# Seven-product block scheme extended from the MLP down projection to most of the up projection, with partial sums kept in DRAM and added by DMA

A Trainium2 kernel in Tile, reviewed for correctness before it was run.

## The reference

~~~python
import math
import jax
import jax.numpy as jnp
from jax import lax
import numpy as np
D_MODEL = 1024
BATCH = 1
SEQ = 512
DEPTH = 2
ROPE_THETA = 10000.0
NORM_EPS = 1e-6
Q_BLOCK = 128
NEG_INF = -1e30
N_BRANCHES = 3
DIFF_HEADS = 4
DIFF_HEAD_DIM = 64
DIFF_V_DIM = 2 * DIFF_HEAD_DIM
DIFF_WIDTH = DIFF_HEADS * DIFF_V_DIM
DIL_PATTERNS = ((128, 1), (512, 4), (2048, 16))
DIL_HEADS = 4
DIL_HEAD_DIM = 64
DIL_WIDTH = DIL_HEADS * DIL_HEAD_DIM
MLA_HEADS = 8
MLA_NOPE_DIM = 64
MLA_ROPE_DIM = 32
MLA_V_DIM = 64
MLA_Q_LORA = 768
MLA_KV_LORA = 256
MLA_WIDTH = MLA_HEADS * MLA_V_DIM
MLP_HIDDEN = 4 * D_MODEL
IN_COLS = (2 * DIFF_HEADS * 2 * DIFF_HEAD_DIM + DIFF_WIDTH
           + len(DIL_PATTERNS) * 3 * DIL_HEADS * DIL_HEAD_DIM
           + MLA_Q_LORA + MLA_KV_LORA + MLA_ROPE_DIM
           + N_BRANCHES * D_MODEL)
kernel_name = "hybrid_gated_diff_dilated_mla_encoder"
def _in_layout():
    segs = [("diff_q", DIFF_HEADS * 2 * DIFF_HEAD_DIM),
            ("diff_k", DIFF_HEADS * 2 * DIFF_HEAD_DIM),
            ("diff_v", DIFF_WIDTH)]
    for g in range(len(DIL_PATTERNS)):
        for t in ("q", "k", "v"):
            segs.append(("dil%d_%s" % (g, t), DIL_HEADS * DIL_HEAD_DIM))
    segs += [("mla_cq", MLA_Q_LORA), ("mla_ckv", MLA_KV_LORA), ("mla_kr", MLA_ROPE_DIM)]
    segs += [("gate%d" % i, D_MODEL) for i in range(N_BRANCHES)]
    layout, off = {}, 0
    for name, w in segs:
        layout[name] = (off, off + w)
        off += w
    return layout
def _rmsnorm(x, g):
    x32 = x.astype(jnp.float32)
    y = x32 * lax.rsqrt(jnp.mean(x32 * x32, axis=-1, keepdims=True) + NORM_EPS)
    return (y * g.astype(jnp.float32)).astype(x.dtype)
def _rope(x, pos):
    half = x.shape[-1] // 2
    inv = ROPE_THETA ** (-jnp.arange(half, dtype=jnp.float32) / half)
    ang = pos[:, None] * inv[None, :]
    cos = jnp.cos(ang)[None, :, None, :].astype(x.dtype)
    sin = jnp.sin(ang)[None, :, None, :].astype(x.dtype)
    x1, x2 = x[..., :half], x[..., half:]
    return jnp.concatenate([x1 * cos - x2 * sin, x2 * cos + x1 * sin], axis=-1)
def _to_qblocks(t):
    b, s = t.shape[:2]
    return t.reshape((b, s // Q_BLOCK, Q_BLOCK) + t.shape[2:]).swapaxes(0, 1)
def _from_qblocks(t):
    nb, b, qb = t.shape[:3]
    return t.swapaxes(0, 1).reshape((b, nb * qb) + t.shape[3:])
def _dense_attention(q, k, v, scale):
    def one(qb):
        s = jnp.einsum('bqhd,bkhd->bhqk', qb, k).astype(jnp.float32) * scale
        p = jax.nn.softmax(s, axis=-1).astype(v.dtype)
        return jnp.einsum('bhqk,bkhd->bqhd', p, v)
    return _from_qblocks(lax.map(one, _to_qblocks(q)))
def _differential_attention(q1, q2, k1, k2, v, lam):
    scale = DIFF_HEAD_DIM ** -0.5
    def one(qs):
        qb1, qb2 = qs
        p1 = jax.nn.softmax(jnp.einsum('bqhd,bkhd->bhqk', qb1, k1).astype(jnp.float32) * scale, axis=-1)
        p2 = jax.nn.softmax(jnp.einsum('bqhd,bkhd->bhqk', qb2, k2).astype(jnp.float32) * scale, axis=-1)
        a = (p1 - lam * p2).astype(v.dtype)
        return jnp.einsum('bhqk,bkhd->bqhd', a, v)
    return _from_qblocks(lax.map(one, (_to_qblocks(q1), _to_qblocks(q2))))
def _dilated_group(q, k, v, window, dilation):
    b, s_len, h, dh = q.shape
    span = window // (2 * dilation)
    blk = span
    n = -(-s_len // (dilation * blk)) * blk
    lp = n * dilation
    nb = n // blk
    pad = lp - s_len
    def blocks(t):
        t = jnp.pad(t, ((0, 0), (0, pad), (0, 0), (0, 0)))
        return t.reshape(b, nb, blk, dilation, h, dh)
    def windows(t):
        tp = jnp.pad(t, [(0, 0), (1, 1)] + [(0, 0)] * (t.ndim - 2))
        return jnp.concatenate([tp[:, :-2], tp[:, 1:-1], tp[:, 2:]], axis=2)
    qb = blocks(q)
    kw = windows(blocks(k))
    vw = windows(blocks(v))
    valid = (jnp.arange(lp) < s_len).reshape(1, nb, blk, dilation)
    valid_w = windows(valid)
    sc = jnp.einsum('bnqchd,bnkchd->bnchqk', qb, kw).astype(jnp.float32) * (dh ** -0.5)
    rel = jnp.arange(3 * blk)[None, :] - blk - jnp.arange(blk)[:, None]
    band = jnp.abs(rel) <= span
    mask = band[None, None, None, None] & valid_w.transpose(0, 1, 3, 2)[:, :, :, None, None, :]
    sc = jnp.where(mask, sc, NEG_INF)
    m = jnp.max(sc, axis=-1, keepdims=True)
    p = jnp.exp(sc - m)
    l = jnp.sum(p, axis=-1, keepdims=True)
    o = jnp.einsum('bnchqk,bnkchd->bnqchd', (p / l).astype(v.dtype), vw)
    lse = (m + jnp.log(l))[..., 0]
    o = o.reshape(b, lp, h, dh)[:, :s_len]
    lse = lse.transpose(0, 1, 4, 2, 3).reshape(b, lp, h)[:, :s_len]
    return o, lse
def _mixer(h, layer_idx, w_in, b_gate, diff_lambda, g_diff, g_cq, g_ckv, w_uq, w_ukv,
           w_o_diff, w_o_dil, w_o_mla, w_out):
    b, s_len, _ = h.shape
    pos = jnp.arange(s_len, dtype=jnp.float32)
    layout = _in_layout()
    def proj(name):
        a, e = layout[name]
        return h @ w_in[:, a:e]
    q = _rope(proj("diff_q").reshape(b, s_len, 2 * DIFF_HEADS, DIFF_HEAD_DIM), pos)
    k = _rope(proj("diff_k").reshape(b, s_len, 2 * DIFF_HEADS, DIFF_HEAD_DIM), pos)
    q = q.reshape(b, s_len, DIFF_HEADS, 2, DIFF_HEAD_DIM)
    k = k.reshape(b, s_len, DIFF_HEADS, 2, DIFF_HEAD_DIM)
    v = proj("diff_v").reshape(b, s_len, DIFF_HEADS, DIFF_V_DIM)
    lam_init = 0.8 - 0.6 * math.exp(-0.3 * layer_idx)
    lp32 = diff_lambda.astype(jnp.float32)
    lam = jnp.exp(jnp.sum(lp32[0] * lp32[1])) - jnp.exp(jnp.sum(lp32[2] * lp32[3])) + lam_init
    o_a = _differential_attention(q[..., 0, :], q[..., 1, :], k[..., 0, :], k[..., 1, :], v, lam)
    o_a = _rmsnorm(o_a, g_diff) * (1.0 - lam_init)
    y_a = o_a.reshape(b, s_len, DIFF_WIDTH) @ w_o_diff
    outs, lses = [], []
    for g, (window, dilation) in enumerate(DIL_PATTERNS):
        qg = _rope(proj("dil%d_q" % g).reshape(b, s_len, DIL_HEADS, DIL_HEAD_DIM), pos)
        kg = _rope(proj("dil%d_k" % g).reshape(b, s_len, DIL_HEADS, DIL_HEAD_DIM), pos)
        vg = proj("dil%d_v" % g).reshape(b, s_len, DIL_HEADS, DIL_HEAD_DIM)
        o_g, lse_g = _dilated_group(qg, kg, vg, window, dilation)
        outs.append(o_g)
        lses.append(lse_g)
    alpha = jax.nn.softmax(jnp.stack(lses, axis=0), axis=0)
    o_b = jnp.sum(alpha[..., None].astype(outs[0].dtype) * jnp.stack(outs, axis=0), axis=0)
    y_b = o_b.reshape(b, s_len, DIL_WIDTH) @ w_o_dil
    c_q = _rmsnorm(proj("mla_cq"), g_cq)
    c_kv = _rmsnorm(proj("mla_ckv"), g_ckv)
    k_rope = _rope(proj("mla_kr").reshape(b, s_len, 1, MLA_ROPE_DIM), pos)
    qh = (c_q @ w_uq).reshape(b, s_len, MLA_HEADS, MLA_NOPE_DIM + MLA_ROPE_DIM)
    q_c = jnp.concatenate([qh[..., :MLA_NOPE_DIM], _rope(qh[..., MLA_NOPE_DIM:], pos)], axis=-1)
    kv = (c_kv @ w_ukv).reshape(b, s_len, MLA_HEADS, MLA_NOPE_DIM + MLA_V_DIM)
    k_c = jnp.concatenate([kv[..., :MLA_NOPE_DIM],
                           jnp.broadcast_to(k_rope, (b, s_len, MLA_HEADS, MLA_ROPE_DIM))], axis=-1)
    v_c = kv[..., MLA_NOPE_DIM:]
    o_c = _dense_attention(q_c, k_c, v_c, (MLA_NOPE_DIM + MLA_ROPE_DIM) ** -0.5)
    y_c = o_c.reshape(b, s_len, MLA_WIDTH) @ w_o_mla
    merged = (jax.nn.sigmoid(proj("gate0") + b_gate[0]) * y_a
              + jax.nn.sigmoid(proj("gate1") + b_gate[1]) * y_b
              + jax.nn.sigmoid(proj("gate2") + b_gate[2]) * y_c)
    return merged @ w_out
def setup_inputs(seed: int = 0) -> dict:
    key = jax.random.key(seed)
    ks = jax.random.split(key, 20)
    def nrm(k, shape, fan_in):
        return jax.random.normal(k, shape, jnp.float32) * (fan_in ** -0.5)
    def gain(k, shape):
        return 1.0 + 0.05 * jax.random.normal(k, shape, jnp.float32)
    return {
        "x": jax.random.normal(ks[0], (BATCH, SEQ, D_MODEL), jnp.float32),
        "w_in": nrm(ks[1], (DEPTH, D_MODEL, IN_COLS), D_MODEL),
        "b_gate": 0.01 * jax.random.normal(ks[2], (DEPTH, N_BRANCHES, D_MODEL), jnp.float32),
        "g_mix": gain(ks[3], (DEPTH, D_MODEL)),
        "diff_lambda": 0.1 * jax.random.normal(ks[4], (DEPTH, 4, DIFF_HEAD_DIM), jnp.float32),
        "g_diff": gain(ks[5], (DEPTH, DIFF_V_DIM)),
        "g_cq": gain(ks[6], (DEPTH, MLA_Q_LORA)),
        "g_ckv": gain(ks[7], (DEPTH, MLA_KV_LORA)),
        "w_uq": nrm(ks[8], (DEPTH, MLA_Q_LORA, MLA_HEADS * (MLA_NOPE_DIM + MLA_ROPE_DIM)), MLA_Q_LORA),
        "w_ukv": nrm(ks[9], (DEPTH, MLA_KV_LORA, MLA_HEADS * (MLA_NOPE_DIM + MLA_V_DIM)), MLA_KV_LORA),
        "w_o_diff": nrm(ks[10], (DEPTH, DIFF_WIDTH, D_MODEL), DIFF_WIDTH),
        "w_o_dil": nrm(ks[11], (DEPTH, DIL_WIDTH, D_MODEL), DIL_WIDTH),
        "w_o_mla": nrm(ks[12], (DEPTH, MLA_WIDTH, D_MODEL), MLA_WIDTH),
        "w_out": nrm(ks[13], (DEPTH, D_MODEL, D_MODEL), D_MODEL),
        "g_mlp": gain(ks[14], (DEPTH, D_MODEL)),
        "w_up": nrm(ks[15], (DEPTH, D_MODEL, MLP_HIDDEN), D_MODEL),
        "w_down": nrm(ks[16], (DEPTH, MLP_HIDDEN, D_MODEL), MLP_HIDDEN),
        "g_final": gain(ks[17], (D_MODEL,)),
    }
def reference(x, w_in, b_gate, g_mix, diff_lambda, g_diff, g_cq, g_ckv, w_uq, w_ukv,
              w_o_diff, w_o_dil, w_o_mla, w_out, g_mlp, w_up, w_down, g_final):
    for l in range(DEPTH):
        h = _rmsnorm(x, g_mix[l])
        x = x + _mixer(h, l, w_in[l], b_gate[l], diff_lambda[l], g_diff[l], g_cq[l], g_ckv[l],
                       w_uq[l], w_ukv[l], w_o_diff[l], w_o_dil[l], w_o_mla[l], w_out[l])
        h = _rmsnorm(x, g_mlp[l])
        x = x + jnp.square(jax.nn.relu(h @ w_up[l])) @ w_down[l]
    return _rmsnorm(x, g_final)
_drawn_inputs = setup_inputs
def setup_inputs(seed=0):
    import zlib
    import numpy as np
    out = dict(_drawn_inputs(seed))
    spreads = {}
    factors = {'b_gate': 8.0, 'g_cq': 8.0, 'g_ckv': 8.0}
    for name, (base, spread) in spreads.items():
        noise = np.random.default_rng([zlib.crc32(name.encode()), seed]).standard_normal(out[name].shape)
        drawn = base * np.exp(spread * noise) if base else spread * noise
        out[name] = jnp.asarray(drawn.astype(out[name].dtype))
    for name, factor in factors.items():
        out[name] = (out[name] * factor).astype(out[name].dtype)
    return out
~~~

## The kernel before

This version passed the check below.

Parts that the change does not touch are left out, as marked.

~~~python
import bisect
import heapq
import math
from contextlib import ExitStack
import concourse.bass as bass
import concourse.tile as tile
from concourse import mybir
from concourse._compat import with_exitstack
from concourse.masks import make_identity
F32 = mybir.dt.float32
F32R = mybir.dt.float32r
I32 = mybir.dt.int32
AF = mybir.ActivationFunctionType
OP = mybir.AluOpType
AX = mybir.AxisListType
PSUM = bass.MemoryType.PSUM
DRAM = bass.MemoryType.DRAM
S = 512
DM = 1024
KD = DM // 128
NL = 2
EPS = 1e-6
NEG = -1e30
LAY = {}
_o = 0
for _n, _w in ([("dq", 512), ("dk", 512), ("dv", 512)]
               + [(f"{t}{g}", 256) for g in range(3) for t in "qkv"]
               + [("cq", 768), ("ckv", 256), ("kr", 32)]
               + [(f"gate{i}", 1024) for i in range(3)]):
    LAY[_n] = _o
    _o += _w
IN_COLS = _o
SEQS = ("rq mq1 mq0 mq2 dv0 g20 mq3 bs0 du0 g21",
        "du1 g24 g22 g23 g25 y20 y21 y22 g26 du2 y23 dv1 du3 g27 y24 y25 y26 y27 bv0 bo00 bv1 g00 g01",
        "bo01 g03 y00 g02 bv2 bs1 bo10 y01 g05 g06 g04 y02 y03 y04 bo11 g07 y05 y06 y07 g10 g11 g12 g14 g13 g16",
        "y10 y11 g17 g15 y12 y13 y14 y15 y16 y17")
PAIRS = (4, 4, 4)
class View:
    __slots__ = ("ap", "buf")
    def __init__(self, ap, buf):
        self.ap, self.buf = ap, buf
    def __getitem__(self, k):
        return View(self.ap[k], self.buf)
    def rearrange(self, s, **kw):
        return View(self.ap.rearrange(s, **kw), self.buf)
    def bitcast(self, dt):
        return View(self.ap.bitcast(dt), self.buf)
    def to_broadcast(self, shape):
        return View(self.ap.to_broadcast(shape), self.buf)
    def unsqueeze(self, axis):
        return View(self.ap.unsqueeze(axis), self.buf)
    @property
    def shape(self):
        return self.ap.shape
class Buf:
    __slots__ = ("space", "words", "tag", "addr", "writes", "reads", "users", "left", "dt", "cls", "tile", "mate", "last")
    def __init__(self, space, words, tag, dt, cls, addr=None):
        self.space, self.words, self.tag, self.addr = space, words, tag, addr
        self.dt, self.cls, self.tile, self.mate = dt, cls, None, None
        self.writes, self.reads = [], []
        self.users = []
        self.last = {}
class Op:
    __slots__ = ("i", "eng", "m", "args", "kw", "dur", "lat", "preds", "npred", "succ", "bufs", "key", "ready",
                 "start", "end", "label", "new", "after", "more")
class Engine:
    def __init__(self, plan, name):
        self.plan, self.name = plan, name
    def __getattr__(self, m):
        def rec(*args, **kw):
            return self.plan.record(self.name, m, args, kw)
        return rec
class Plan:
    ROW = 2048
    def __init__(self, nc, sb, ps, base, slots, opts):
# ... lines 76 to 83 left out
        self.nconst = 0
        for n in ("tensor", "scalar", "vector", "gpsimd", "sync"):
            setattr(self, n, Engine(self, n))
    def _view(self, shape, dt, buf):
# ... lines 88 to 93 left out
        v = View(ap, buf)
        if len(shape) == 3:
            v = v.rearrange("p (a b) -> p a b", b=shape[2])
        elif len(shape) == 4:
            v = v.rearrange("p (a b c) -> p a b c", b=shape[2], c=shape[3])
        return v
    def const(self, words, dt=F32):
        b = Buf("S", words, "const", dt, None, self.nconst)
        self.nconst += 1
        return self._view([128, words], dt, b)
    def tile(self, shape, dt, tag):
        n = 1
        for d in shape[1:]:
# ... lines 107 to 111 left out
    def together(self, a, b):
        a.buf.mate, b.buf.mate = b.buf, a.buf
    def dram(self, real):
        return View(real, Buf("D", 0, "dram", None, None, 0))
    def region(self, v):
        ap = v.ap
        if v.buf.space == "D":
            return (1, 1)
        key = (v.buf.space, v.buf.words, ap.offset, ap.ap)
        r = self.regs.get(key)
        if r is None:
            row = self.ROW
            p0, c0 = divmod(ap.offset, row)
            rows, cols = [p0], [c0]
            for k, (st, n) in enumerate(ap.ap):
                if k == 0 or st and st % row == 0:
                    rows = [p + st // row * i for p in rows for i in range(n)]
                elif st:
                    cols = [c + st * i for c in cols for i in range(n)]
            g = 1 if v.buf.words <= 64 else 16
            m = q = 0
            for c in set(c // g for c in cols):
                m |= 1 << c
            for p in rows:
                q |= 1 << p
            r = self.regs[key] = (q, m)
        return r
    def record(self, eng, m, args, kw):
        op = Op()
        op.i, op.eng, op.m, op.args, op.kw = len(self.ops), eng, m, args, kw
        op.label = self.label
        op.key = op.i - self.boost
        op.after = self.after
        reads, writes = [], []
        outs = [args[0]] + ([kw["accum_out"]] if kw.get("accum_out") is not None else [])
        ins = list(args[1:]) + [v for k, v in kw.items() if k != "accum_out"]
        for v in outs:
            if isinstance(v, View):
                writes.append(v)
        for v in ins:
            if isinstance(v, View):
                reads.append(v)
        acc = m == "matmul" and not kw["start"]
        preds = set()
        op.bufs, op.new, op.succ = [], [], []
        def hit(a, b):
            return a[0] & b[0] and a[1] & b[1]
        for v in reads:
            r = self.region(v)
            b = v.buf
            for w, wr in b.writes:
                if hit(wr, r):
                    preds.add(w.i)
            b.reads.append((op, r))
            if b not in op.bufs:
                op.bufs.append(b)
        for v in writes:
            r = self.region(v)
            b = v.buf
            if not b.writes:
                op.new.append(b)
            elif eng == "tensor":
                preds.add(b.writes[-1][0].i)
            for w, wr in b.writes:
                if hit(wr, r) and b.space != "D":
                    preds.add(w.i)
            for w, wr in b.reads:
                if w is not op and hit(wr, r):
                    preds.add(w.i)
            def inside(x):
                return not x[0] & ~r[0] and not x[1] & ~r[1]
            if not acc:
                b.reads = [x for x in b.reads if x[0] is op or not inside(x[1])]
            b.writes = [x for x in b.writes if b.space == "D" or not inside(x[1])] + [(op, r)]
            if b not in op.bufs:
# ... lines 187 to 190 left out
        self.more = 0.0
        op.dur, op.lat = self.cost(eng, m, args, kw, reads, writes)
        op.more = self.more
        self.ops.append(op)
        return op
    def cost(self, eng, m, args, kw, reads, writes):
        def free(v):
            n = 1
            for d in (v.shape if isinstance(v, View) else v.shape)[1:]:
                n *= d
            return n
        o = args[0]
        if "dma" in m:
            def run(v):
# ... lines 205 to 209 left out
                return r
            src = args[1]
            size = 4 * free(o) * o.shape[0]
            b = 4 * min(run(o), run(src))
            k = size / b
            per = next((c for w, c in ((64, 9), (128, 15), (256, 22), (512, 31), (1024, 65)) if b <= w), 112 * b / 2048)
            lat = k * per / 16
            out = not isinstance(o, View) or o.buf.space == "D"
            rows = min([bin(r[0]).count("1") for r in (self.region(v) for v in (o, src) if isinstance(v, View)
                                              and v.buf.space == "S")])
            self.more = 1100 if out else 2000
            if b > 64 and rows >= 16:
                self.more += 1.2 * lat * (128 / rows - 1)
            if out and b <= 16:
                self.more += k * {4: 16, 8: 5, 16: 3}[b]
            if not out and b == 8:
                self.more += 2000
            if not (isinstance(src, View) and src.buf.space == "S") and any(
                    st == 0 for st, _ in (src.ap if isinstance(src, View) else src).ap):
                self.more += 2200
            return 900 if eng == "gpsimd" else 475 if k <= 256 else 600, lat
        n = free(o)
        psum = any(isinstance(v, View) and v.buf.space == "P" for v in reads)
        if m == "transpose":
            return 109, 200
        if m == "matmul":
            r = args[2]
            f = free(r)
            if r.ap.dtype == F32:
                if self.label == "warm":
                    return 8 * f / 2.4, 200
                return 214 if f == 1 else 4 * f / 2.4, 200
            return max(109, 0.4415 * f + 5), 200
        if eng == "scalar":
            d = n / 1.2 + (52 if psum else 94)
            if isinstance(kw.get("scale"), View) or isinstance(kw.get("bias"), View):
                d += 93
            if kw.get("accum_out") is not None:
                d += 93
            return d, 155
        if m == "reduce_max":
            n = free(args[1])
        if m == "tensor_scalar" and n > 64 and not psum:
            return n / 1.92 + 130, 130
        if m == "tensor_scalar" and psum and n > 8:
            return n / 0.96 + 125, 130
        if m == "scalar_tensor_tensor" and isinstance(args[2], View):
            return n / 0.96 + 130, 130
        return n / 0.96 + 69, 130
    def schedule(self):
        ops = self.ops
        o = self.o
        N = len(ops)
# ... lines 263 to 267 left out
        for b in self.all_bufs():
            b.left = len(b.users)
            b.users.sort(key=lambda x: x.i)
        done = [False] * N
# ... lines 272 to 279 left out
        def fits(op, new):
# ... lines 281 to 283 left out
            k = bisect.bisect_left(evs, frontier)
            while k < len(evs) and evs[k] < op.i:
                i = evs[k]
                k += 1
                if not done[i]:
                    for b in alloc_at[i]:
                        if b.addr is None and b not in new:
                            need[b.cls] += 1
                            if need[b.cls] > total[b.cls]:
                                return False
                    for b in rel[i]:
                        need[b.cls] -= 1
            return True
        npred = [len(op.preds) for op in ops]
        for op in ops:
            for p in op.preds:
                ops[p].succ.append(op.i)
        engs = ["tensor", "vector", "scalar", "gpsimd", "sync"]
        pend = {e: [] for e in engs}
        avail = {e: [] for e in engs}
        free_t = {e: o["begin"].get(e, 0.0) for e in engs}
        ready = [op.after for op in ops]
        for op in ops:
            if not npred[op.i]:
                heapq.heappush(pend[op.eng], (ready[op.i], op.i))
        frees = []
        dmaq = ("gpsimd", "sync")
        flow = {e: [] for e in dmaq}
        flow_t = 0.0
# ... lines 313 to 325 left out
        def try_alloc(op):
            new = [b for b in op.bufs if b.cls and b.addr is None]
            if not new:
                return True
            for b in list(new):
                if b.mate is not None and b.mate not in new:
                    new.append(b.mate)
            v = version * N + frontier
            if blocked_version.get(op.i) == v:
                return False
            blocked_version[op.i] = v
            if op.i - frontier > min(ahead.get(b.tag, 10 ** 6) for b in new):
                return False
            for b in new:
                if not free[b.cls] or cnt.get(b.tag, 0) >= lim.get(b.tag, 10 ** 6) and op.i != frontier:
                    return False
            if not fits(op, new):
                return False
            if any(len(free[b.cls]) < sum(x.cls == b.cls for x in new) for b in new):
                return False
            for b in new:
                if op.eng == "gpsimd" and o["lifo"]:
                    k = max(free[b.cls])
                    free[b.cls].remove(k)
# ... lines 350 to 500 left out
    def real(self, v):
# ... lines 502 to 506 left out
        if b.tile is None:
            pool, tag = (self.ps, f"b{b.addr}") if b.space == "P" else (self.sb, f"s{b.cls}_{b.addr}" if b.cls else f"c{b.addr}")
            self.ntile = getattr(self, "ntile", 0) + 1
            b.tile = pool.tile([128, b.words], b.dt, name=f"{b.tag}_{self.ntile}", tag=tag, bufs=1,
# ... lines 511 to 536 left out
def trunk(ctx, tc, x, w_in, b_gate, g_mix, diff_lambda, g_diff, g_cq, g_ckv, w_uq, w_ukv,
# ... lines 538 to 541 left out
    sb = ctx.enter_context(tc.tile_pool(name="sb", bufs=1))
    ps = ctx.enter_context(tc.tile_pool(name="ps", bufs=1, space=PSUM))
    dr = ctx.enter_context(tc.tile_pool(name="dr", bufs=1, space=DRAM))
# ... lines 545 to 551 left out
    def T(tag, shape=None, dt=F32):
        if shape is None:
            shape = dict(t=[128, S], th=[128, S], o=[128, S], p=[128, S], pd=[128, 1024], raw=[128, 1024]).get(tag, [128, 2, S])
        return plan.tile(shape, dt, tag)
    def H(tag):
        return T(tag, [128, 2, S], F32R)
    def small(n, dt=F32):
        return plan.tile([128, n], dt, "sm")
    def P(tag, shape=(128, S)):
        return plan.bank(shape, tag)
    def dma(dst, src):
        return plan.sync.dma_start(dst, src)
    def copy(dst, src, scale=1.0):
        return act.activation(dst, src, AF.Copy, scale=scale)
    CR = plan.const(1024).rearrange("p (a n) -> p a n", a=2)
    R = plan.const(512)
# ... lines 568 to 582 left out
    mark("")
    def load(src, kc, n):
        v = T("raw")[:, :kc * n].rearrange("p (k n) -> p k n", n=n)
        plan.gpsimd.dma_start(v, src)
        return v
    def wview(w, k0, kc, c0, n):
        return w[k0 * 128:(k0 + kc) * 128, c0:c0 + n].rearrange("(k p) n -> p k n", p=128)
    def pair():
        wh = T("w", [128, 1024], F32R)
        wl = T("w", [128, 1024], F32R)
        plan.together(wh, wl)
        return wh, wl
    def split(src, kc, n, pieces=None):
        wh, wl = pair()
        if pieces is None:
# ... lines 598 to 602 left out
        return v[0], v[1]
    def wblock(w, k0, kc, c0, n=128):
        return split(load(wview(w, k0, kc, c0, n), kc, n), kc, n)
    def mm3(o, wh, wl, acts, c0=0, m=128, first=True, last=True, kw=0):
        n = len(acts)
        for k in range(n):
# ... lines 609 to 612 left out
            ten.matmul(o, ll, acts[k][:, 0], start=False, stop=last and k == n - 1)
    def hilo(dst, src):
        copy(dst[:, 0], src)
        dve.tensor_sub(dst[:, 1], src, dst[:, 0])
# ... lines 617 to 637 left out
    def far_sums(a):
# ... lines 639 to 647 left out
        d = plan.dram(dr.tile([S], F32, name=f"fs{un[0]}"))
# ... lines 649 to 652 left out
    def far_spread(st, t=None):
        un[0] += 1
        d = plan.dram(dr.tile([S], F32, name=f"fp{un[0]}"))
# ... lines 656 to 664 left out
    xs = [plan.dram(dr.tile([128, 2, S], F32, name=f"xs{k}")) for k in range(4)]
    h = [None] * KD
    class Norm:
        def __init__(self, gvec):
            self.g = gvec
            self.acc = None
        def chunk(self, k, xk):
            self.split(k, xk)
            self.sq(xk)
        def split(self, k, xk):
# ... lines 675 to 677 left out
            dve.scalar_tensor_tensor(h[k][:, 1], xk, g, h[k][:, 0], OP.mult, OP.subtract)
        def sq(self, xk):
            if self.acc is None:
                self.acc = T("acc", [128, S])
# ... lines 682 to 686 left out
        def stat(self, d):
# ... lines 688 to 693 left out
            return o
    def vec(src, n):
        t = plan.const(n)
        dma(t, src.rearrange("(k p) -> p k", p=128))
# ... lines 698 to 739 left out
    def layer(l, norm):
        mark("start")
        lam_init = 0.8 - 0.6 * math.exp(-0.3 * l)
        W = w_in[l]
# ... lines 744 to 852 left out
        krd = plan.dram(dr.tile([32, 2, S], F32, name=f"krd{l}"))
# ... lines 854 to 871 left out
        kdr = [plan.dram(dr.tile([2, 64, 2, S], F32, name=f"kdr{l}_{k}")) for k in range(4)]
# ... lines 873 to 880 left out
        V = [H("v").rearrange("p a (b c) -> p (a b) c", c=256) for _ in range(4)]
        def vwrite(dst, src, scale):
            for hd in range(2):
                hi, lo = (0, 64) if hd == 0 else (192, 128)
                s_ = src[:, 64 * hd:64 * hd + 64]
                copy(dst[:, hi:hi + 64], s_, scale=scale)
                dve.scalar_tensor_tensor(dst[:, lo:lo + 64], s_, scale, dst[:, hi:hi + 64],
                                         OP.mult, OP.subtract)
        def vproj(o, wh, wl, acts, b, n, first=True, last=True):
            for k in range(len(acts)):
                a0 = acts[k][:, 0, 128 * b:128 * b + 128]
# ... lines 892 to 906 left out
        rqd = plan.dram(dr.tile([2, 128, 2, S], F32, name=f"rqd{l}"))
# ... lines 908 to 969 left out
        def av_head(av, i, O):
# ... lines 971 to 975 left out
            dve.tensor_sub(O[r, 1], t[r], O[r, 0])
        def softmax_block(sp, n, scale, tgt):
            m = small(1)
            dve.reduce_max(m, sp, axis=AX.X)
# ... lines 980 to 982 left out
            return lsum
        def av_dense(av, V, pb, hf, last=True):
            for kp in range(2):
                t = transposed([pb[j][:, 128 * (2 * kp + kj):128 * (2 * kp + kj) + 128]
# ... lines 987 to 1016 left out
        def qk_unit(cols, near=False):
# ... lines 1018 to 1035 left out
            dq = plan.dram(dr.tile([64, 2, 2, S], F32, name=f"dq{un[0]}"))
            dk = plan.dram(dr.tile([64, 2, 2, 2, S], F32, name=f"dk{un[0]}"))
# ... lines 1038 to 1050 left out
        def diff_v(hp):
            VH, VL = (H("v").rearrange("p a (b c) -> p (a b) c", c=256) for _ in range(2))
# ... lines 1053 to 1116 left out
        def dil_v(parts, VT):
# ... lines 1118 to 1130 left out
            for g, pr in parts:
                if g == 0:
                    un[0] += 1
                    vd = plan.dram(dr.tile([S, 256], F32, name=f"vd{un[0]}"))
# ... lines 1135 to 1140 left out
        WIN = (0, 64, 192, 256)
        def dil_scores(hs, st):
# ... lines 1143 to 1165 left out
            d0 = plan.dram(dr.tile([S, 2], F32, name=f"ml{un[0]}"))
# ... lines 1167 to 1189 left out
            dve.tensor_sub(d[:, 4:8], ml12[:, :, 0], top)
            act.activation(e, d, AF.Exp, scale=sc)
            dve.tensor_mul(l_[:, 0:4], e[:, 0:4], mlp[:, :, 1])
            dve.tensor_mul(l_[:, 4:8], e[:, 4:8], ml12[:, :, 1])
# ... lines 1194 to 1198 left out
            d1 = plan.dram(dr.tile([S], F32, name=f"al{un[0]}"))
# ... lines 1200 to 1202 left out
            for b in range(4):
                dve.tensor_scalar(p12[:, b], p12[:, b], a[:, 4 + b:5 + b], None, op0=OP.mult)
                dve.tensor_scalar(p0[:, b], p0[:, b], a0[:, b:b + 1], None, op0=OP.mult)
            st["p"] = p0, p12
        def dil_out(VT, pr, i, O, st):
            p0, p12 = st["p"]
            vs = slice(128 * i, 128 * i + 128)
            r, o = (slice(0, 64), slice(64, 128)) if i == 0 else (slice(64, 128), slice(0, 64))
            tt = T("oo", [128, 512])
            for hf in range(2):
                av = P("av", [128, 2, 2, 128])
                t = transposed([p12[:, 2 * hf + j, 128 * g:128 * g + 128] for g in range(2) for j in range(2)])
                for g in range(2):
                    for j in range(2):
# ... lines 1217 to 1224 left out
            for hf in range(2):
# ... lines 1226 to 1232 left out
                an = av.rearrange("p j u (k r) -> p j u k r", r=4)
                for rows, u in ((o, 0), (r, 0), (r, 1)):
                    dve.tensor_add(tn[r, hf], tn[r, hf], an[rows, :, u])
            copy(O[r, 0], tt[r])
            dve.tensor_sub(O[r, 1], tt[r], O[r, 0])
        th, accs, merged, held = {}, {}, {}, {}
        def gate(br, m):
            wh, wl = wblock(W, 0, 8, LAY[f"gate{br}"] + 128 * m)
            pg = P("mm")
            mm3(pg, wh, wl, h)
            t = T("th")
            dve.tensor_mul(t, pg, R)
            act.activation(t, t, AF.Tanh, bias=bg[:, br, m:m + 1], scale=0.5)
            th[br, m] = t
        def ymerge(br, wo, Os, m):
            Os = [Os[k] for k in sorted(Os)]
            kc = len(Os)
            n = min(1024 // kc, 512)
            if 128 * m % n == 0:
                held["y"] = wblock(wo[l], 0, kc, 128 * m, n)
            py = P("mm")
            mm3(py, *held["y"], Os, c0=128 * m % n)
            t = th.pop((br, m))
            if br == 2:
                if m % 2 == 0:
                    held["a"] = T("co")
                accs[m] = held["a"][:, m % 2]
                dve.scalar_tensor_tensor(accs[m], t, 1.0, py, OP.add, OP.mult)
            else:
                dve.scalar_tensor_tensor(t, t, 1.0, py, OP.add, OP.mult)
                dve.tensor_add(accs[m], accs[m], t)
            if br == 1:
                mg = H("qk" if m < 6 else "om")
                copy(mg[:, 0], accs[m], scale=0.5)
                dve.scalar_tensor_tensor(mg[:, 1], accs[m], 0.5, mg[:, 0], OP.mult, OP.subtract)
                merged[m] = mg
        A = []
# ... lines 1270 to 1306 left out
        def dil_shared(pr):
            def go():
                c = 128 * pr
                q2, kks = qk_unit([LAY["q0"] + c, LAY["q0"] + c + 64, LAY["k0"] + c, LAY["k0"] + c + 64], near=True)
                for i in range(2):
                    hs.setdefault((pr, i), [None] * 3)[0] = (q2[:, i], kks[i])
# ... lines 1313 to 1348 left out
        def run(items, feed):
            ta, tb = sum(x[0] for x in items), sum(x[1] for x in feed)
            ca = cb = 0.0
            feed = list(feed)
            while items or feed:
                if items and (not feed or cb * ta >= tb * ca):
                    cost, needs, fn = items.pop(0)
                    while not set(needs) <= emitted:
                        n, c, f = feed.pop(0)
                        mark(n)
                        f()
                        cb += c
                        emitted.add(n)
                    mark("A")
                    fn()
                    ca += cost
                else:
                    n, c, f = feed.pop(0)
                    mark(n)
                    f()
                    cb += c
                    emitted.add(n)
        emitted = set()
        run(A[:16], seqs[0])
        run(A[16:24], seqs[1])
        run(A[24:], seqs[2])
        run([], seqs[3])
        merged = [merged[m] for m in range(KD)]
        mark("wout")
        def x_back():
            ts = [T("xt", [128, 2, S]) for _ in range(4)]
            for i in range(4):
                dma(ts[i], xs[i])
            return ts, [t[:, i] for t in ts for i in range(2)]
        xm, xt = x_back()
        n2 = Norm(gmlp)
        for mp in range(4):
            for i in range(2):
                m = 2 * mp + i
                wh, wl = wblock(w_out[l], 0, 8, 128 * m)
                p = P("mm")
                mm3(p, wh, wl, merged)
                dve.tensor_add(xt[m], xt[m], p)
                n2.chunk(m, xt[m])
            dma(xs[mp], xm[mp])
        mark("mlp")
        last = l == NL - 1
        nn = Norm(vec(g_final if last else g_mix[l + 1], KD))
        R2 = None
        HB = S // 2
        sums = {}
        def up_pair(c0):
            b = T("hb", [128, 2, 2, HB])
            for i in range(2):
                wh, wl = wblock(w_up[l], 0, 8, c0 + 128 * i)
                p = P("mm")
                mm3(p, wh, wl, h)
                t = T("t")
                act.activation(t, p, AF.Relu)
                act.activation(b[:, i].rearrange("p t n -> p (t n)"), t, AF.Square)
            t13, t24 = T("ht", [128, 2, HB]), T("ht", [128, 2, HB])
            dve.tensor_sub(t13[:, 0], b[:, 0, 1], b[:, 0, 0])
            dve.tensor_sub(t13[:, 1], b[:, 1, 1], b[:, 0, 1])
            dve.tensor_sub(t24[:, 0], b[:, 1, 1], t13[:, 0])
            dve.tensor_sub(t24[:, 1], t24[:, 0], b[:, 1, 0])
            parts = []
            for src in (b[:, :, 0], t13, t24):
                u = T("u", [128, 2, 2, HB], F32R)
                copy(u[:, 0], src)
                dve.tensor_sub(u[:, 1], src, u[:, 0])
                parts += [u[:, :, 0], u[:, :, 1]]
            if "u" not in sums:
                sums["u"] = T("u", [128, 2, 2, HB], F32R)
                u = sums["u"][:, 0]
            else:
                u = sums.pop("u")[:, 1]
            hilo(u, b[:, 1, 1])
            b11, b21, t1, t3, t2, t4 = parts
            return [b11, b21, u, t4, t1, t2, t3]
        def down_weights(k0, n, mp):
            rows = w_down[l][128 * k0:128 * k0 + 256 * n, 256 * mp:256 * mp + 256].rearrange("(j i p) n -> p i j n", i=2, p=128)
            raw = [load(rows[:, i], n, 256).rearrange("p j (o n) -> p j o n", o=2) for i in range(2)]
            def four(t):
                return t[:, :256 * n].rearrange("p (a j n) -> p a j n", a=2, n=128)
            s12, s34 = four(T("ss", [128, 1024])), four(T("ss", [128, 1024]))
            dve.tensor_add(s12[:, 0], raw[0][:, :, 1], raw[1][:, :, 1])
            dve.tensor_sub(s12[:, 1], s12[:, 0], raw[0][:, :, 0])
            dve.tensor_sub(s34[:, 0], raw[0][:, :, 0], raw[0][:, :, 1])
            dve.tensor_sub(s34[:, 1], raw[1][:, :, 0], s12[:, 1])
            wh, wl = pair()
            a1 = [four(w) for w in (wh, wl)]
            for i in range(2):
                copy(a1[0][:, i], raw[i][:, :, 0])
                dve.tensor_sub(a1[1][:, i], raw[i][:, :, 0], a1[0][:, i])
            a2 = four(T("w", [128, 1024], F32R))
            copy(a2[:, 0], raw[1][:, :, 1])
            dve.tensor_sub(a2[:, 1], raw[1][:, :, 1], a2[:, 0])
            ws = []
            for s_ in (s12, s34):
                wh, wl = pair()
                copy(four(wh), s_)
                dve.tensor_sub(four(wl), s_, four(wh))
                ws += [(four(wh)[:, a], four(wl)[:, a]) for a in range(2)]
            s1, s2, s3, s4 = ws
            return [(a1[0][:, 0], a1[1][:, 0]), (a1[0][:, 1], a1[1][:, 1]), s4, (a2[:, 0], a2[:, 1]), s1, s2, s3]
        def product(o, n, ws, us):
            wh, wl = ws[n]
            for j, u in enumerate(us):
                u0, u1 = u[n][:, 0], u[n][:, 1]
                ten.matmul(o, wh[:, j], u0, start=j == 0, stop=False)
                ten.matmul(o, wh[:, j], u1, start=False, stop=False)
                ten.matmul(o, wl[:, j], u0, start=False, stop=j == len(us) - 1)
        BANKS = ((0, 1), (5, 6), (3, 4), (2,))
        def down(k0, n, mp, us):
            ws = down_weights(k0, n, mp)
            pb = []
            for ns in BANKS:
                p = P("x0", [128, 2, HB])
                for k, i in enumerate(ns):
                    product(p[:, k], i, ws, us)
                pb.append(p)
            return pb
        def keep(g, mp, pb):
            if g == 0:
                t = T("da", [128, 2, 2, HB])
                if mp == 0:
                    sums["w"] = T("da", [128, 4, HB])
                sums[mp] = [t[:, 0], t[:, 1], T("db", [128, 2, HB]), sums["w"][:, mp]]
            for k in range(4):
                d, p = sums[mp][k], pb[k] if k < 3 else pb[k][:, 0]
                if g == 0:
                    copy(d, p)
                else:
                    dve.tensor_add(d, d, p)
        def outputs(mp):
            c = T("hb", [128, 2, 2, HB])
            p12, p67, p45, p3 = sums[mp]
            dve.tensor_add(c[:, 0, 0], p12[:, 0], p12[:, 1])
            dve.tensor_add(p12[:, 0], p12[:, 0], p67[:, 0])
            dve.tensor_add(p67[:, 0], p12[:, 0], p67[:, 1])
            dve.tensor_add(p12[:, 0], p12[:, 0], p45[:, 1])
            dve.tensor_sub(c[:, 1, 0], p67[:, 0], p45[:, 0])
            dve.tensor_add(c[:, 0, 1], p12[:, 0], p3)
            dve.tensor_add(c[:, 1, 1], p12[:, 0], p67[:, 1])
            return [c[:, o].rearrange("p t n -> p (t n)") for o in range(2)]
        def up_chunk(c):
            wh, wl = wblock(w_up[l], 0, 8, c)
            p = P("mm")
            mm3(p, wh, wl, h)
            t = T("t")
            act.activation(t, p, AF.Relu)
            dve.scalar_tensor_tensor(t, p, 0.0, t, OP.max, OP.mult)
            u = H("u")
            hilo(u, t)
            return u
        first = 0
        for g, n in enumerate(PAIRS):
            us = []
            for j in range(n):
                us.append(up_pair(256 * (first + j)))
                if g == 0 and j == 0:
                    Rt2 = n2.stat(DM)
                    sq = small(4)
                    dve.tensor_mul(sq, Rt2, Rt2)
                    R2 = R
                    copy(R2, spread(sq))
            for mp in range(4):
                keep(g, mp, down(2 * first, n, mp, us))
            first += n
        us = [up_chunk(128 * c) for c in range(2 * first, 32)]
        first *= 2
        xm, xt = x_back()
        for mp in range(4):
            cs = outputs(mp)
            for i in range(2):
                m = 2 * mp + i
                dve.tensor_mul(cs[i], cs[i], R2)
                dve.tensor_add(xt[m], xt[m], cs[i])
        for mp in range(4):
            if last and mp == 3:
                break
            pp = [P("mm"), P("mm")]
            for i in range(2):
                wh, wl = wblock(w_down[l], first, len(us), 256 * mp + 128 * i)
                mm3(pp[i], wh, wl, us)
            for i in range(2):
                m = 2 * mp + i
                t = T("t")
                dve.tensor_mul(t, pp[i], R2)
                dve.tensor_add(xt[m], xt[m], t)
                if last:
                    nn.sq(xt[m])
                else:
                    dma(xs[m // 2][:, m % 2], xt[m])
                    nn.chunk(m, xt[m])
        if not last:
            return nn
        for k in range(6):
            copy(xt[k], xt[k], scale=nn.g[:, k:k + 1])
        orow = out[0].rearrange("(p r) d -> r p d", r=4)
        ws = [wblock(w_down[l], first, len(us), 128 * m) for m in (6, 7)]
        for hh in range(2):
            cs = slice(256 * hh, 256 * hh + 256)
            pp = [P("mm")[:, :256], P("mm")[:, :256]]
            for i in range(2):
                mm3(pp[i], *ws[i], [u[:, :, cs] for u in us])
            sums = [nn.acc]
            for i in range(2):
                xm = xt[6 + i][:, cs]
                t = T("t")
                dve.tensor_mul(t[:, cs], pp[i], R2[:, cs])
                dve.tensor_add(xm, xm, t[:, cs])
                sq = T("t")
                act.activation(sq[:, cs], xm, AF.Square)
                copy(xm, xm, scale=nn.g[:, 6 + i:7 + i])
                sums.append(sq)
            p = P("tp")
            for n, sq in enumerate(sums):
                for j in range(2):
                    c = 256 * hh + 128 * j
                    ten.matmul(p[:, j:j + 1], sq[:, c:c + 128], ones, start=n == 0 and j == 0, stop=n == 2 and j == 1)
            v = small(2)
            dve.tensor_scalar(v, p[:, 0:2], 1.0 / DM, EPS, op0=OP.mult, op1=OP.add)
            y = rsqrt(v, 2)
            for j in range(2):
                r = 2 * hh + j
                ot = T("v", [128, 2, S])
                for q in range(2):
                    p = P("x0")
                    for k in range(4):
                        ten.transpose(p[:, 128 * k:128 * k + 128], xt[4 * q + k][:, 128 * r:128 * r + 128], ident)
                    if q == 0:
                        copy(ot[:, q], p, scale=y[:, j:j + 1])
                    else:
                        dve.tensor_scalar(ot[:, q], p, y[:, j:j + 1], None, op0=OP.mult)
# ... lines 1584 to 1588 left out
_INS = ["x", "w_in", "b_gate", "g_mix", "diff_lambda", "g_diff", "g_cq", "g_ckv", "w_uq", "w_ukv",
        "w_o_diff", "w_o_dil", "w_o_mla", "w_out", "g_mlp", "w_up", "w_down", "g_final"]
_OUTS = [((1, 512, 1024), "float32")]
def _constants():
# ... lines 1593 to 1595 left out
    def table(half, rep):
# ... lines 1597 to 1599 left out
        return np.tile(cs.astype(np.float32), (rep, 1))
# ... lines 1601 to 1607 left out
def kernel(**inputs):
    import numpy as _np
    import concourse.bacc as _bacc
    import concourse.tile as _tile
    from concourse import mybir as _mybir
    from concourse.bass_utils import run_bass_kernel_spmd as _run
    nc = _bacc.Bacc("TRN2", target_bir_lowering=False, num_devices=1)
    arrays, args = {}, []
    given = {n: _np.ascontiguousarray(inputs[n]) for n in _INS}
    given.update(_constants())
    for name, a in given.items():
        arrays[f"in_{name}_dram"] = a
        args.append(nc.dram_tensor(f"in_{name}_dram", a.shape, _mybir.dt.from_np(a.dtype), kind="ExternalInput").ap())
    for i, (shape, dtype) in enumerate(_OUTS):
        dt = _mybir.dt.from_np(_np.dtype(dtype))
        args.append(nc.dram_tensor(f"out_{i}_dram", shape, dt, kind="ExternalOutput").ap())
    with _tile.TileContext(nc) as tc:
        trunk(tc, *args)
    r = _run(nc, [arrays], core_ids=[0])
    got = tuple(r.results[0][f"out_{i}_dram"] for i in range(len(_OUTS)))
    return got[0]
~~~

## The change

The MLP up projection now uses the same seven-product Winograd form as the down projection for hidden pairs 2 to 13, while the first and last two pairs keep the plain form. The input scaled by `gmlp` is split once, during the output projection, into the eight hi/lo operands that both forms read. To make room for them, the seven partial products of the down projection move out of SBUF into DRAM tiles that later groups add to with accumulating DMAs. Pairs are regrouped as 4, 4, 3, 3, which leaves four hidden chunks for the plain tail.

~~~diff
--- before.py
+++ after.py
@@ -33,9 +33,10 @@
 SEQS = ("rq mq1 mq0 mq2 dv0 g20 mq3 bs0 du0 g21",
         "du1 g24 g22 g23 g25 y20 y21 y22 g26 du2 y23 dv1 du3 g27 y24 y25 y26 y27 bv0 bo00 bv1 g00 g01",
         "bo01 g03 y00 g02 bv2 bs1 bo10 y01 g05 g06 g04 y02 y03 y04 bo11 g07 y05 y06 y07 g10 g11 g12 g14 g13 g16",
         "y10 y11 g17 g15 y12 y13 y14 y15 y16 y17")
-PAIRS = (4, 4, 4)
+PAIRS = (4, 4, 3, 3)
+UP = frozenset(range(2, 14))
 class View:
     __slots__ = ("ap", "buf")
     def __init__(self, ap, buf):
         self.ap, self.buf = ap, buf
@@ -147,8 +148,10 @@
         ins = list(args[1:]) + [v for k, v in kw.items() if k != "accum_out"]
         for v in outs:
             if isinstance(v, View):
                 writes.append(v)
+        if kw.get("accum_op") is not None:
+            ins.append(args[0])
         for v in ins:
             if isinstance(v, View):
                 reads.append(v)
         acc = m == "matmul" and not kw["start"]
@@ -1381,87 +1384,120 @@
                 dma(ts[i], xs[i])
             return ts, [t[:, i] for t in ts for i in range(2)]
         xm, xt = x_back()
         n2 = Norm(gmlp)
+        HB = S // 2
+        sums, hq2 = {}, []
+        def n2_parts(mp):
+            b = T("hb", [128, 2, 2, HB])
+            for i in range(2):
+                copy(b[:, i].rearrange("p t n -> p (t n)"), xt[2 * mp + i], scale=gmlp[:, 2 * mp + i:2 * mp + i + 1])
+            return halves(b, len(UP) < 16)
+        def shared(tag):
+            if tag not in sums:
+                sums[tag] = T("u", [128, 2, 2, HB], F32R)
+                return sums[tag][:, 0]
+            return sums.pop(tag)[:, 1]
+        def halves(b, both=False):
+            t13, t24 = T("ht", [128, 2, HB]), T("ht", [128, 2, HB])
+            dve.tensor_sub(t13[:, 0], b[:, 0, 1], b[:, 0, 0])
+            dve.tensor_sub(t13[:, 1], b[:, 1, 1], b[:, 0, 1])
+            dve.tensor_sub(t24[:, 0], b[:, 1, 1], t13[:, 0])
+            dve.tensor_sub(t24[:, 1], b[:, 1, 0], t24[:, 0])
+            parts = []
+            for src in (b[:, :, 0], t24, t13):
+                u = T("u", [128, 2, 2, HB], F32R)
+                copy(u[:, 0], src)
+                dve.tensor_sub(u[:, 1], src, u[:, 0])
+                parts += [u[:, :, 0], u[:, :, 1]]
+            u = shared("22")
+            hilo(u, b[:, 1, 1])
+            b11, b21, t2, t4, t1, t3 = parts
+            res = [b11, b21, u, t4, t1, t2, t3]
+            if both:
+                u = shared("12")
+                hilo(u, b[:, 0, 1])
+                res.append(u)
+            return res
         for mp in range(4):
             for i in range(2):
                 m = 2 * mp + i
                 wh, wl = wblock(w_out[l], 0, 8, 128 * m)
                 p = P("mm")
                 mm3(p, wh, wl, merged)
                 dve.tensor_add(xt[m], xt[m], p)
-                n2.chunk(m, xt[m])
+                n2.sq(xt[m])
+            hq2.append(n2_parts(mp))
             dma(xs[mp], xm[mp])
         mark("mlp")
         last = l == NL - 1
         nn = Norm(vec(g_final if last else g_mix[l + 1], KD))
         R2 = None
-        HB = S // 2
-        sums = {}
-        def up_pair(c0):
-            b = T("hb", [128, 2, 2, HB])
-            for i in range(2):
-                wh, wl = wblock(w_up[l], 0, 8, c0 + 128 * i)
-                p = P("mm")
-                mm3(p, wh, wl, h)
-                t = T("t")
-                act.activation(t, p, AF.Relu)
-                act.activation(b[:, i].rearrange("p t n -> p (t n)"), t, AF.Square)
-            t13, t24 = T("ht", [128, 2, HB]), T("ht", [128, 2, HB])
-            dve.tensor_sub(t13[:, 0], b[:, 0, 1], b[:, 0, 0])
-            dve.tensor_sub(t13[:, 1], b[:, 1, 1], b[:, 0, 1])
-            dve.tensor_sub(t24[:, 0], b[:, 1, 1], t13[:, 0])
-            dve.tensor_sub(t24[:, 1], t24[:, 0], b[:, 1, 0])
-            parts = []
-            for src in (b[:, :, 0], t13, t24):
-                u = T("u", [128, 2, 2, HB], F32R)
-                copy(u[:, 0], src)
-                dve.tensor_sub(u[:, 1], src, u[:, 0])
-                parts += [u[:, :, 0], u[:, :, 1]]
-            if "u" not in sums:
-                sums["u"] = T("u", [128, 2, 2, HB], F32R)
-                u = sums["u"][:, 0]
-            else:
-                u = sums.pop("u")[:, 1]
-            hilo(u, b[:, 1, 1])
-            b11, b21, t1, t3, t2, t4 = parts
-            return [b11, b21, u, t4, t1, t2, t3]
-        def down_weights(k0, n, mp):
-            rows = w_down[l][128 * k0:128 * k0 + 256 * n, 256 * mp:256 * mp + 256].rearrange("(j i p) n -> p i j n", i=2, p=128)
+        def weights(w, k0, n, c0):
+            rows = w[128 * k0:128 * k0 + 256 * n, c0:c0 + 256].rearrange("(j i p) n -> p i j n", i=2, p=128)
             raw = [load(rows[:, i], n, 256).rearrange("p j (o n) -> p j o n", o=2) for i in range(2)]
-            def four(t):
-                return t[:, :256 * n].rearrange("p (a j n) -> p a j n", a=2, n=128)
-            s12, s34 = four(T("ss", [128, 1024])), four(T("ss", [128, 1024]))
-            dve.tensor_add(s12[:, 0], raw[0][:, :, 1], raw[1][:, :, 1])
-            dve.tensor_sub(s12[:, 1], s12[:, 0], raw[0][:, :, 0])
-            dve.tensor_sub(s34[:, 0], raw[0][:, :, 0], raw[0][:, :, 1])
-            dve.tensor_sub(s34[:, 1], raw[1][:, :, 0], s12[:, 1])
-            wh, wl = pair()
-            a1 = [four(w) for w in (wh, wl)]
-            for i in range(2):
-                copy(a1[0][:, i], raw[i][:, :, 0])
-                dve.tensor_sub(a1[1][:, i], raw[i][:, :, 0], a1[0][:, i])
-            a2 = four(T("w", [128, 1024], F32R))
-            copy(a2[:, 0], raw[1][:, :, 1])
-            dve.tensor_sub(a2[:, 1], raw[1][:, :, 1], a2[:, 0])
-            ws = []
-            for s_ in (s12, s34):
-                wh, wl = pair()
-                copy(four(wh), s_)
-                dve.tensor_sub(four(wl), s_, four(wh))
-                ws += [(four(wh)[:, a], four(wl)[:, a]) for a in range(2)]
-            s1, s2, s3, s4 = ws
-            return [(a1[0][:, 0], a1[1][:, 0]), (a1[0][:, 1], a1[1][:, 1]), s4, (a2[:, 0], a2[:, 1]), s1, s2, s3]
-        def product(o, n, ws, us):
+            def cut(src):
+                t = T("w", [128, 1024], F32R)[:, :256 * n].rearrange("p (a j n) -> p a j n", a=2, n=128)
+                copy(t[:, 0], src)
+                dve.tensor_sub(t[:, 1], src, t[:, 0])
+                return t[:, 0], t[:, 1]
+            def add(op, a, b):
+                t = T("ss", [128, 512])[:, :128 * n].rearrange("p (j n) -> p j n", n=128)
+                op(t, a, b)
+                return t
+            a11, a21, a12, a22 = (raw[i][:, :, o] for i in range(2) for o in range(2))
+            p1 = cut(a11)
+            s1 = add(dve.tensor_add, a21, a22)
+            s2 = add(dve.tensor_sub, s1, a11)
+            p6 = cut(s2)
+            p7 = cut(add(dve.tensor_sub, a11, a21))
+            p5 = cut(s1)
+            p2 = cut(a12)
+            p4 = cut(a22)
+            p3 = cut(add(dve.tensor_sub, a12, s2))
+            return [p1, p2, p3, p4, p5, p6, p7]
+        def product(o, n, ws, us, first=True, last=True):
             wh, wl = ws[n]
             for j, u in enumerate(us):
                 u0, u1 = u[n][:, 0], u[n][:, 1]
-                ten.matmul(o, wh[:, j], u0, start=j == 0, stop=False)
+                ten.matmul(o, wh[:, j], u0, start=first and j == 0, stop=False)
                 ten.matmul(o, wh[:, j], u1, start=False, stop=False)
-                ten.matmul(o, wl[:, j], u0, start=False, stop=j == len(us) - 1)
-        BANKS = ((0, 1), (5, 6), (3, 4), (2,))
+                ten.matmul(o, wl[:, j], u0, start=False, stop=last and j == len(us) - 1)
+        def up_pair(n):
+            b = T("hb", [128, 2, 2, HB])
+            flat = b.rearrange("p i t n -> p (i t n)")
+            if n not in UP:
+                for i in range(2):
+                    wh, wl = wblock(w_up[l], 0, 8, 256 * n + 128 * i)
+                    p = P("mm", [128, 2, HB])
+                    for t, ks in ((0, (0, 1)), (1, (7, 2))):
+                        mm3(p[:, t], wh, wl, [hq2[k // 2][ks[k % 2]] for k in range(KD)])
+                    act.activation(b[:, i], p, AF.Relu)
+                act.activation(flat, flat, AF.Square)
+                return b
+            ws = weights(w_up[l], 0, 4, 256 * n)
+            pw, px, py, pz = (P("x0", [128, 2, HB]) for _ in range(4))
+            x, y, z = T("t"), T("ht", [128, 2, HB]), T("ht", [128, 2, HB])
+            product(pw[:, 0], 0, ws, hq2)
+            copy(x[:, :HB], pw[:, 0])
+            product(px[:, 1], 5, ws, hq2)
+            product(px[:, 0], 1, ws, hq2)
+            dve.tensor_add(y, px, x[:, :HB].unsqueeze(1).to_broadcast([128, 2, HB]))
+            act.activation(b[:, 0, 0], y[:, 0], AF.Relu)
+            product(py[:, 1], 6, ws, hq2)
+            product(py[:, 0], 4, ws, hq2)
+            copy(x[:, HB:], py[:, 0])
+            dve.tensor_add(z, py, y[:, 1:2].to_broadcast([128, 2, HB]))
+            dve.tensor_add(b[:, 1, 1], z[:, 1], x[:, HB:])
+            product(pz[:, 1], 3, ws, hq2)
+            product(pz[:, 0], 2, ws, hq2)
+            dve.tensor_add(flat[:, HB:3 * HB].rearrange("p (a n) -> p a n", a=2), z, pz)
+            act.activation(flat[:, HB:], flat[:, HB:], AF.Relu)
+            act.activation(flat, flat, AF.Square)
+            return b
+        BANKS = ((0, 5), (6, 4), (1, 3), (2,))
         def down(k0, n, mp, us):
-            ws = down_weights(k0, n, mp)
+            ws = weights(w_down[l], k0, n, 256 * mp)
             pb = []
             for ns in BANKS:
                 p = P("x0", [128, 2, HB])
                 for k, i in enumerate(ns):
@@ -1469,44 +1505,42 @@
                 pb.append(p)
             return pb
         def keep(g, mp, pb):
             if g == 0:
-                t = T("da", [128, 2, 2, HB])
-                if mp == 0:
-                    sums["w"] = T("da", [128, 4, HB])
-                sums[mp] = [t[:, 0], t[:, 1], T("db", [128, 2, HB]), sums["w"][:, mp]]
+                un[0] += 1
+                sums[mp] = [plan.dram(dr.tile([128, n], F32, name=f"da{un[0]}_{n}")) for n in (1024, 768)]
+            t = T("da", [128, 4, HB]), T("da", [128, 4, HB])[:, :3]
             for k in range(4):
-                d, p = sums[mp][k], pb[k] if k < 3 else pb[k][:, 0]
+                if k < 3:
+                    copy(t[k // 2][:, 2 * (k % 2):2 * (k % 2) + 2], pb[k])
+                else:
+                    copy(t[1][:, 2], pb[k][:, 0])
+            for d, x in zip(sums[mp], t):
+                x = x.rearrange("p a n -> p (a n)")
                 if g == 0:
-                    copy(d, p)
+                    plan.gpsimd.dma_start(d, x)
                 else:
-                    dve.tensor_add(d, d, p)
+                    plan.gpsimd.dma_start(d, x, accum_op=OP.add)
         def outputs(mp):
             c = T("hb", [128, 2, 2, HB])
-            p12, p67, p45, p3 = sums[mp]
-            dve.tensor_add(c[:, 0, 0], p12[:, 0], p12[:, 1])
-            dve.tensor_add(p12[:, 0], p12[:, 0], p67[:, 0])
-            dve.tensor_add(p67[:, 0], p12[:, 0], p67[:, 1])
-            dve.tensor_add(p12[:, 0], p12[:, 0], p45[:, 1])
-            dve.tensor_sub(c[:, 1, 0], p67[:, 0], p45[:, 0])
-            dve.tensor_add(c[:, 0, 1], p12[:, 0], p3)
-            dve.tensor_add(c[:, 1, 1], p12[:, 0], p67[:, 1])
+            a, b = T("da", [128, 4, HB]), T("da", [128, 4, HB])[:, :3]
+            for d, x in zip(sums[mp], (a, b)):
+                dma(x.rearrange("p a n -> p (a n)"), d)
+            p1, p6, p7, p5 = (a[:, k] for k in range(4))
+            p2, p4, p3 = (b[:, k] for k in range(3))
+            dve.tensor_add(p6, p6, p1)
+            dve.tensor_add(p7, p7, p6)
+            dve.tensor_add(c[:, 0, 0], p1, p2)
+            dve.tensor_add(c[:, 1, 0], p7, p4)
+            dve.tensor_add(c[:, 1, 1], p7, p5)
+            dve.tensor_add(p6, p6, p5)
+            dve.tensor_add(c[:, 0, 1], p6, p3)
             return [c[:, o].rearrange("p t n -> p (t n)") for o in range(2)]
-        def up_chunk(c):
-            wh, wl = wblock(w_up[l], 0, 8, c)
-            p = P("mm")
-            mm3(p, wh, wl, h)
-            t = T("t")
-            act.activation(t, p, AF.Relu)
-            dve.scalar_tensor_tensor(t, p, 0.0, t, OP.max, OP.mult)
-            u = H("u")
-            hilo(u, t)
-            return u
         first = 0
         for g, n in enumerate(PAIRS):
             us = []
             for j in range(n):
-                us.append(up_pair(256 * (first + j)))
+                us.append(halves(up_pair(first + j)))
                 if g == 0 and j == 0:
                     Rt2 = n2.stat(DM)
                     sq = small(4)
                     dve.tensor_mul(sq, Rt2, Rt2)
@@ -1514,9 +1548,15 @@
                     copy(R2, spread(sq))
             for mp in range(4):
                 keep(g, mp, down(2 * first, n, mp, us))
             first += n
-        us = [up_chunk(128 * c) for c in range(2 * first, 32)]
+        us = []
+        for n in range(first, 16):
+            b = up_pair(n)
+            for i in range(2):
+                u = H("u")
+                hilo(u, b[:, i].rearrange("p t n -> p (t n)"))
+                us.append(u)
         first *= 2
         xm, xt = x_back()
         for mp in range(4):
             cs = outputs(mp)
~~~

## The check

The check is the build for the chip, then a run in the instruction-level simulator with its race detector on. The run must end, and the outputs must be finite and agree with the reference within bounds. The ways it can end:

A. it passes
B. a data race: two accesses to the same memory (SBUF, PSUM or DRAM) that nothing orders, a PSUM bank conflict among them
C. a semaphore race: a wait that different increments can meet, or an increment or clear that is not ordered with a wait and can change what the wait sees
D. deadlock or hang: instructions wait on each other for ever, whether the build finds the cycle, the simulator stops, or the run times out
E. NaN or inf turns up in an output or on the way
F. wrong values: finite, but they differ from the reference by more than the check allows
G. a read of memory that was never written or still holds another tile's data, or an access out of bounds
H. the build refuses the kernel: no space, an operand or instruction that the hardware rules do not allow, or a check of the builder such as low-precision accumulation
I. the chip stops the program with an error

## The review, before the run

**Block algebra, right operand.** In `halves`, `t13` holds T1 = B12−B11 and T3 = B22−B12. `t24` holds T2 = B22−T1 and T4 = B21−T2, so the sign of T4 is flipped from before. The sources run `b[:, :, 0], t24, t13`, and the unpack `b11, b21, t2, t4, t1, t3` matches that order. The result list lines up with P1 to P7.

**Left operand.** The generator yields (i,o) = 00, 01, 10, 11, which is A11, A21, A12, A22 as named. s1 = A21+A22, s2 = s1−A11, A11−A21 and A12−s2 are the Winograd sums. Rows map as 256j+128i+p, matching pair j and half i for both w_up and w_down.

**Up recombination.**
- `y` = (P2+P1, P6+P1) and `z` = (P5+U2, P7+U2).
- `b[:, 1, 1]` = U3+P5.
- `flat[:, HB:3 * HB]` = (U4+P3, U3+P4), which is C12 and C21.

Quarter 0 gets its Relu from `y[:, 0]` and quarters 1 to 3 from `flat[:, HB:]`. Everything is then squared once.

**Down recombination.** `BANKS` ((0,5),(6,4),(1,3),(2,)) stores p1,p6,p7,p5 and p2,p4,p3, the order `outputs` unpacks. C21 now adds p4, which agrees with the new T4.

**Plain pairs.** Indices (0,1) and (7,2) are B11,B21 and B12,B22. Entry 7 exists because `len(UP) < 16` is true (12).

**PSUM.** Two groups share a bank but run one after the other. The Trainium skill's PSUM page says the start matmul clears written bits over the bank and leaves the data, so the finished half survives. Unwritten halves of `pw` and of the last down bank are never read. Each vector add takes at most one PSUM input.

**DRAM sums.** At g=0 a plain DMA writes all 1024 and 768 columns, so no accumulate meets unwritten memory. For later groups `ins.append(args[0])` makes the accumulate a reader, so the planner puts it after the earlier writes, which its DRAM rule would otherwise skip. Tile then sees overlapping writes to one DRAM tile and supplies the wait. The skill's DMA page allows accumulation only from the GpSimd queue and requires waiting on the earlier DMA; the code uses `plan.gpsimd`. Both sides are F32. The read in `outputs` depends on every recorded write.

**Shared tiles.** `shared("22")` and `shared("12")` are each called four times for the input. Key "22" is called 14 times over the groups, so nothing is left over. One tile spans groups three and four, with its halves written separately and their readers tracked.

**Tail.** `first` reaches 14. Pairs 14 and 15 give four chunks, and `first *= 2` gives 28, so `w_down` rows 28 to 31 are used. `h` is no longer rewritten by `n2`, and its MLP readers, `up_chunk` and the old `up_pair`, are gone.

**Slots.** This place deserves the least trust, because the slot table is not shown and does not change. In the 1024-word class, a four-pair down step held h 8, da 5, u 14 and about 8 weight buffers, near 35. It now holds 16 input parts, 14 u and 7 w, near 37; the `da` pair comes later as `w` drains. The four `db` tiles leave the 512 class and `ss` moves in. Two extra slots are modest, and 208 KiB is about 52 such slots before constants. In the MLP, mates are only needed by `wblock`, and the frontier operation is exempt from tag limits. In program order the four `x0` banks fit in eight.

**Numerics.** Every product keeps its three hi/lo terms, and one more level of Winograd sums costs a few ulps. `R2` still scales the output once.

Chances: A 0.72, B 0.04, C 0.01, D 0.06, E 0.01, F 0.05, G 0.02, H 0.08, I 0.01.

Forecast: A

## The result

The version passed the check. It also gave the right result on a Trainium2 chip.

## Which parts matter

Each of these was run through the same check:

- the change without its part at lines 1473 to 1503 (from `t = T("da", [128, 2, 2, HB])`) of the kernel before: gave wrong values ("output 0 (1, 512, 1024): relative error 1.022e+00 (under 2e-2 is asked for); farthest at (0, 406, 657): -1.8668127059936523 for 3.738286018371582")

## Why

**Product order from `BANKS` to `outputs`.** `BANKS = ((0, 5), (6, 4), (1, 3), (2,))` fills the banks with (P1, P6), (P7, P5), (P2, P4) and P3. The new `keep` copies them into two tiles in that order, and `outputs` names them `p1, p6, p7, p5` and `p2, p4, p3`. The four sums are then P1+P2, P1+P6+P7+P4, P1+P6+P7+P5 and P1+P6+P5+P3.

The run with a part left out decides how tight this link is. Lines 1473 to 1503 of the kernel before are the bodies of `keep` and `outputs`, and `up_chunk`. Keeping the old bodies under the new `BANKS` makes the first sum P1+P6, the C21 sum P1+P7+P5−P2, and the other two wrong as well. That run ended with finite values and a relative error of 1.022e+00. The same old body also subtracts the slot that held P4 under the old `BANKS`, while `dve.tensor_sub(t24[:, 1], b[:, 1, 0], t24[:, 0])` has flipped the sign of T4. The run does not separate the order from the sign.

**Accumulation in DRAM.** At g = 0 a plain `plan.gpsimd.dma_start(d, x)` writes every column of the 1024- and 768-wide tiles. The three later groups use `accum_op=OP.add`. The planner's write-after-write rule skips DRAM (`b.space != "D"`). `ins.append(args[0])` therefore makes each accumulate a reader too, and so a successor of every earlier write. Tile supplies the wait for completion. The load in `outputs` is a read, so it follows every recorded write. Without the `ins.append` line nothing in the printed part of `record` would order an accumulate after the first store; not run.

**Up recombination.** `y` holds P2+P1 and P6+P1, and `z` holds P5 and P7 each added to `y[:, 1]`. Then `b[:, 1, 1]` is `z[:, 1]` plus P5, and `flat[:, HB:3 * HB]` receives the C12 and C21 quarters, adjacent in the (i, t, n) layout. Copying `pw[:, 0]` and `py[:, 0]` into `x` leaves each vector add at most one PSUM input.

**Two groups in one bank.** `product(px[:, 1], 5, ...)` ends before `product(px[:, 0], 1, ...)` starts. The PSUM page of the Trainium skill says the starting matmul clears the written bits of the bank and not its data, so the finished half stays. `preds.add(b.writes[-1][0].i)` keeps tensor writes to one bank in order. On the chip, interleaving the two groups would make the first overwrite its partial sum; not run.

**Input operands.** `halves(b, len(UP) < 16)` returns eight parts since `UP` has 12 members. The plain pairs read entry 7 (B12) and entry 2 (B22). `up_pair(14)` and `up_pair(15)` are outside `UP`, and `first *= 2` gives 28, matching four tail chunks.

**Slots.** The table is not printed, and the change does not touch it. The version passed. The run with the old `keep`, which holds `da` and `db` in SBUF, also built and finished, so the slots sufficed in that form too.

The evidence does not settle how far the accumulate ordering would slip without its new line, nor how much accuracy the extra Winograd level costs. Only agreement within the allowed bound is shown.

## On a chip

Read-modify-write DMAs on the same DRAM bytes have to be ordered on the chip: the Trainium skill's page "DMA: Bandwidth & Descriptors" says nothing holds the bytes between the read and the write, so a wait on the earlier DMA's semaphore is needed. The check's race detector covers DRAM accesses that nothing orders, and the version passed it; the chip run also gave the right result.

## The review in hindsight

The forecast was right. The step that the extra run bears on was the recombination check: "stores p1,p6,p7,p5 and p2,p4,p3, the order `outputs` unpacks. C21 now adds p4, which agrees with the new T4." The run without the new `keep` and `outputs` gave wrong values, so the result depends on this link; the other links were not tested by a run. The reading of `ins.append(args[0])` was also sound, though no run tests that line alone.

"Slots. This place deserves the least trust" was a fair doubt given a table left out above; the run that kept the partial sums in SBUF still finished. One real weakness: "one more level of Winograd sums costs a few ulps" was stated without numbers. The pass shows only that the error stays inside the bound.

## What to carry to other kernels

When a change permutes or re-signs intermediate products, follow each index from the place that stores it to the place that unpacks it: here the old consumer under the new order ran to the end and gave a relative error above 1. When plain stores become accumulating DMAs, check that the first pass writes every byte, and that any scheduler of the kernel's own whose write-after-write rule skips DRAM treats the destination as read. The Trainium skill's DMA page asks that the earlier DMA's semaphore be waited for before an accumulate touches the same bytes.
